# A change to a kernel

A Trainium2 kernel in raw Bass. Each change is traced through the code before it is run; then its result is given, and at the end why.

## The inputs

From the reference program:

~~~python
D_MODEL = 2048
BATCH = 1
SEQ = 256
DEPTH = 1
MIX_DIM = D_MODEL
RWKV_HEAD = 64
RWKV_DIM = MIX_DIM // 2
RWKV_HEADS = RWKV_DIM // RWKV_HEAD
RWKV_DECAY_LORA = max(32, int(round(1.8 * RWKV_DIM ** 0.5 / 32)) * 32)
RWKV_AAA_LORA = max(32, int(round(1.8 * RWKV_DIM ** 0.5 / 32)) * 32)
RWKV_MV_LORA = max(32, int(round(0.6 * RWKV_DIM ** 0.5 / 32)) * 32)
RWKV_GATE_LORA = max(32, int(round(0.6 * RWKV_DIM ** 0.8 / 32)) * 32)
RWKV_GN_EPS = RWKV_HEAD * 1e-5
RWKV_L2_EPS = 1e-12
GDN_HEAD = 128
GDN_V_DIM = MIX_DIM - RWKV_DIM
GDN_V_HEADS = GDN_V_DIM // GDN_HEAD
GDN_QK_HEADS = GDN_V_HEADS // 2
GDN_QK_DIM = GDN_QK_HEADS * GDN_HEAD
GDN_CONV = 4
GDN_CHUNK = 64
GDN_L2_EPS = 1e-6
GDN_NORM_EPS = 1e-6
D_FF = -(-8 * D_MODEL // (3 * 256)) * 256
NORM_EPS = 1e-5
N_RWKV_IN = 3 * RWKV_DIM + RWKV_DECAY_LORA + RWKV_AAA_LORA + RWKV_GATE_LORA
N_GDN_IN = 2 * GDN_QK_DIM + 2 * GDN_V_DIM + 2 * GDN_V_HEADS
N_IN = N_RWKV_IN + N_GDN_IN
N_MIXERS = 4
EPS = 1e-6
def setup_inputs(seed=0):
    out = dict(first_inputs(seed))
    for name, value in second_inputs(seed + 1).items():
        if name != "x":
            out[name + "_2"] = value
    return out
def setup_inputs(seed=0):
    import zlib
    import numpy as np
    out = dict(_drawn_inputs(seed))
    spreads = {}
    factors = {'rwkv_w_up': 25.684,
     'rwkv_a0': 2.918,
     'rwkv_k_k': 12.072,
     'rwkv_r_k': 2.847,
     'rwkv_ln_b': 5.388,
     'ffn_conv_b_2': 8.0}
    for name, (base, spread) in spreads.items():
        noise = np.random.default_rng([zlib.crc32(name.encode()), seed]).standard_normal(out[name].shape)
        drawn = base * np.exp(spread * noise) if base else spread * noise
        out[name] = __import__('jax').numpy.asarray(drawn.astype(out[name].dtype))
    for name, factor in factors.items():
        out[name] = (out[name] * factor).astype(out[name].dtype)
    return out
~~~

## The kernel

This version passes the check below. Parts that the changes do not touch are left out, as marked.

~~~python
from contextlib import ExitStack
import concourse.bass as bass
from concourse import mybir
F32 = mybir.dt.float32
F32R = mybir.dt.float32r
ALU = mybir.AluOpType
ACT = mybir.ActivationFunctionType
AX_X = mybir.AxisListType.X
P = 128
T = 256
D = 2048
KT = D // P
FT = 5632 // P
C = 64
NCH = T // C
NT = T // P
UNIT = 2048
RAW_SLOTS, HI_SLOTS = 4, 2
GROUP = 8
UG = KT // 2
R_DIM, R_HEADS, R_HEAD = 1024, 16, 64
PAIRS = R_HEADS // 2
# ... lines 23 to 27 left out
STATE_BANKS, O_BANKS, TURN_BANKS, Y_BANKS = (1, 5), (7, 4), (6, 3), (2, 6, 3, 2)
N_RWKV = 3360
DECAY_RATE = 0.6065306597126334
BESIDE = [(1, 1), (1, 3), (2, 1), (2, 3), (3, 1), (3, 3), (4, 1), (4, 2), (4, 3), (5, 1), (5, 2), (5, 3)]
FILLS = ["lbr"] * 8 + ["tok", "lkr", "tok"] * 4 + ["tok", "lkr"] * 4 + ["tm"] * 4
TP = 260
PAD = TP - T
LAST = 60
T_WA, T_G0, T_G1 = 0, 1, 2
T_R, T_K, T_V, T_GQ, T_GK, T_GV, T_Z = 3, 11, 19, 27, 31, 35, 43
NTILES = 51
# ... lines 39 to 45 left out
PACKS = [
    [("attn_norm_w", 16)],
    [("ffn_norm_w", 16), ("final_norm_w", 16), ("mix_norm_2", 16), ("ffn_norm_2", 16),
     ("gdn_norm_w", 1), ("fox_q_gain_2", 1), ("fox_k_gain_2", 1)],
    [("rwkv_mu", 27), ("rwkv_w0", 8), ("rwkv_a0", 8), ("rwkv_k_k", 8), ("rwkv_k_a", 8), ("rwkv_r_k", 8),
     ("rwkv_ln_w", 8), ("rwkv_ln_b", 8)],
# ... lines 52 to 54 left out
COL, _c = {}, 0
for _pack in PACKS:
    for _name, _rows in _pack:
        COL[_name] = _c
        _c += _rows
COL["mix_gain"] = _c
VEC_COLS = _c + 16
def build(nc, io, out):
    with ExitStack() as ctx:
        sems, counts = {}, {}
        after = dict(prob_normed=("r1_summed", 8), prob_made=("r1_out", 8), pt_turned=("u_summed", 8), pt_made=("u_out", 8),
                     att_summed=("s_summed", 6), score_max=("s_out", 6))
        def S(name):
            if name in after:
                name = after[name][0]
            if name not in sems:
                sems[name] = ctx.enter_context(nc.semaphore(name))
            return sems[name]
        def tick(ins, name, by=1):
            ins.then_inc(S(name), by)
            counts[name] = counts.get(name, 0) + by
            return counts[name]
        def waiter(engine):
            seen = {}
            def got(name, by=1):
                seen[name] = seen.get(name, after[name][1] if name in after else 0) + by
                engine.wait_ge(S(name), seen[name])
            return got
        def own(engine, name):
            engine.wait_ge(S(name), counts[name])
        def at(name, shape, offset, dt=F32):
            return nc.alloc_sbuf_tensor_at(name, shape, dt, offset=offset)
# ... lines 87 to 89 left out
        ident = at("ident", [P, P], o); o += 512
        ones = at("ones", [P, P], o); o += 512
        headones = at("headones", [P, P], o); o += 512
        rstd = at("rstd", [P, T], o); o += 1024
        vec = at("vec", [P, VEC_COLS], o); o += VEC_COLS * 4
        o = (o + 1023) // 1024 * 1024
        X = at("X", [P, KT, T], o); o += 16384
# ... lines 97 to 101 left out
        h0 = o
        H_ROWS = at("H_ROWS", [P, 2, KT * T + 128], h0, F32R); o += 33792
        r2 = o
# ... lines 105 to 108 left out
        upper2 = at("upper2", [P, 2, P], masks)
        upper, upper_eq = upper2[:, 0, :], upper2[:, 1, :]
        off = at("off", [P, 6, P], masks + 1024)
        chunk_go = at("chunk_go", [P, T], masks + 4096)
# ... lines 113 to 122 left out
        VPACK = at("VPACK", [P, len(PACKS), P], r2 + 16384)
        NSQ = at("NSQ", [P, KT, T], r2)
        PR = at("PR", [P, NTILES, TP], r2)
        a3 = r2 + 53056
# ... lines 127 to 137 stand in the diff
        BON = at("BON", [P, PAIRS, T], a3 + 24576)
        WA_UP = at("WA_UP", [P, R_DIM], a3 + 24576)
        EG = at("EG", [P, PAIRS, T], a3 + 32768)
        G_UP = at("G_UP", [P, 2, R_DIM], a3 + 40960)
        GATE = at("GATE", [P, PAIRS, T], a3 + 40960)
        VTOK = at("VTOK", [P, SLOTS, C], a3 + 32768)
        BTOK = at("BTOK", [P, SLOTS, C], r2 + T_V * TP * 4 + 16)
        packed = r2 + 1024
        upper2_c = at("upper2_c", [P, 2, C], packed)
        off_c = at("off_c", [P, 6, C], packed + 512)
        ident_c = at("ident_c", [P, C], h0 + 33280)
# ... lines 149 to 157 left out
        KTOK = at("KTOK", [P, SLOTS, C], w0 + 32768)
# ... lines 159 to 169 left out
        ROWS = at("ROWS", [P, T], a3 + 28672)
# ... lines 171 to 195 left out
        HID = at("HID", [P, 2, FT, T], r2, F32R)
        f0 = r2 + 2 * FT * T * 4
# ... lines 198 to 217 left out
        SC = at("SC", [P, 3, 384], r2 + 91136)
        PT = at("PT", [P, 2, 384], r2 + 95744)
# ... lines 220 to 226 stand in the diff
        fox = io["fox_w_in_2"][0]
        wup2 = io["ffn_w_up_2"][0]
        U_MISC1, U_IN = 0, 4
        U_OUT = U_IN + 6 * UG
# ... lines 231 to 236 left out
        U_DOWN2 = U_FFN2 + 11 * UG
        U_END = U_DOWN2 + FT
        N_MISC1, N_IN = 0, 8
        N_OUT = N_IN + 48
# ... lines 241 to 245 left out
        N_DOWN2 = N_FFN2 + 88
        N_END = N_DOWN2 + 16
        M_IN, M_OUT, M_FFN1, M_DOWN1, M_FOX, M_OUT2, M_FFN2, M_DOWN2 = 2, 44, 58, 135, 149, 191, 205, 282
        landed = [S(f"weights_landed_{i}") for i in range(RAW_SLOTS)]
        unit_used = S("unit_used")
        hi_made, lo_made = S("hi_made"), S("lo_made")
        bank_freed = S("bank_freed")
        tile_summed = S("tile_summed")
        FREE_UNITS, FREE_BANKS = RAW_SLOTS, 8
# ... lines 255 to 269 left out
        def _(sp):
# ... lines 271 to 343 left out
            sp.wait_ge(S("rows_made"), 1)
            sp.dma_start(rows_out[0:8, :], ROWS[32:40, :]).then_inc(S("row_kept"), 16)
# ... lines 346 to 352 stand in the diff
                    sp.dma_start(dst[64 * e:64 * e + 64], rows_e.unsqueeze(0).broadcast_to([64, G_QK, T]))\
                        .then_inc(S("rows_landed"), 16)
            sp.wait_ge(S("hr_inv"), 2)
            sp.dma_start(rows_out[16:24, :], rstd[0:8, :]).then_inc(S("row_kept"), 16)
            sp.wait_ge(S("row_kept"), 48)
            spread(INV_QK, 16, 8, "forget_rows")
            sp.wait_ge(S("y_summed"), 4)
            spread(QG, 0, 8)
            sp.wait_ge(S("wt_summed"), 4)
# ... lines 362 to 384 left out
            stream(U_OUT2, 2, lambda g, j: [
# ... lines 386 to 397 stand in the diff
                tick(nc.gpsimd.affine_select(out=dst, in_=dst, compare_op=op, fill=fill, base=base,
                                             pattern=pattern, channel_multiplier=mult), "pool_step")
                own(pool, "pool_step")
            tick(nc.gpsimd.memset(small[:, 66:67], 0.0), "pool_step")
            nc.gpsimd.memset(VPACK[:, 2, :], 0.0).then_inc(S("vpack_zeroed"), 1)
# ... lines 403 to 406 left out
            nc.gpsimd.memset(G_UP[:, 1, :], 0.0).then_inc(S("vpack_zeroed"), 1)
# ... lines 408 to 432 left out
            pool.sem_inc(S("masks_made"), 1)
            def presum(sq, n, left=1):
                while n > left:
                    n //= 2
                    tick(nc.gpsimd.tensor_tensor(sq[:, 0:n, :], sq[:, 0:n, :], sq[:, n:2 * n, :], ALU.add), "pool_step")
                    own(pool, "pool_step")
# ... lines 439 to 459 stand in the diff
                pool.wait_ge(S("lbr_out"), 2 * b + 2)
                s8 = slice(8 * b, 8 * b + 8)
                lt = LBR[:, s8, 0, :]
                tick(nc.gpsimd.tensor_tensor(TT[:, s8, :], lt, each(off_c[:, 0, :]), ALU.mult), "pool_step")
# ... lines 464 to 466 left out
                nc.gpsimd.tensor_tensor(LO[:, s8, :], lt, each(off_c[:, 1, :]), ALU.mult).then_inc(S("lo_started"), 1)
# ... lines 468 to 490 left out
        def _(act):
# ... lines 492 to 505 left out
            def summed(n0, f, u_end, g=None, nf=8, step=8):
                if f < nf - 1:
                    v = n0 // 8 * 7 + f + 1
                    act.wait_ge(tile_summed, v if g is None else g * 7 + v)
                else:
                    v = u_end + FREE_UNITS
                    act.wait_ge(unit_used, v if g is None else g * step + v)
            def group_phase(u0, groups, evac=None, n0=0):
                def rest(g):
                    for j in range(2, UG):
                        hi(u0 + j, g, UG)
                    hi(u0 + UG, g, UG)
                    if evac:
                        evac(g)
                    hi(u0 + UG + 1, g, UG)
                with act.Fori(0, groups) as g:
                    rest(g)
# ... lines 523 to 599 left out
                    root(0)
# ... lines 601 to 614 stand in the diff
                        got("softplus_abs")
                        A(RWK[32:40, 1, :], RWK[32:40, 1, :], ACT.Exp, scale=-1.0).then_inc(S("softplus_exp"), 1)
                    if (g, j) == (5, 4):
                        got("kq_made")
                        A(KSQ[:], KQ[:], ACT.Square).then_inc(S("hr_sq"), 1)
# ... lines 620 to 643 stand in the diff
                    .then_inc(S("gate_out"), 1)
# ... lines 645 to 649 left out
            A(k_left, COLS[:, :, 3, :], ACT.Exp).then_inc(S("cols_exp"), 1)
# ... lines 651 to 796 left out
            def down(u0, n0=None, last=False):
                b = u0
# ... lines 799 to 806 stand in the diff
                        h_tiles(2, range(4 * j, 4 * j + 4), n0)
                    elif not last:
                        if j == 2:
                            squares(SQA[0], 0, 8)
                        gained_squares(SQA[1], 0, range(4 * j - 8, 4 * j - 4))
                    hi(b + 2 + j)
                with act.Fori(0, 4) as i:
                    for j in range(4):
                        hi(b + 6 + j, i, 4)
                if last:
                    return
                hi(b + 22)
                hi(b + 23)
                act.wait_ge(S("half_summed"), 2)
                h_tiles(2, range(8, KT), n0)
# ... lines 822 to 877 left out
            for h in range(A_HEADS + 2):
                z = h % 2
                if h < A_HEADS:
                    got("score_max", 2)
                    for n, c0, w in ((0, 0, P), (1, P, T)):
                        A(SC[:, h % 3, c0:c0 + w], SC[:, h % 3, c0:c0 + w], ACT.Exp, scale=-1.0,
                          bias=AST[:, h % 3, n:n + 1], accum_out=AST[:, h % 3, 2 + n:3 + n]).then_inc(S("prob_made"), 1)
# ... lines 885 to 892 left out
            def tail_ffn2(g, j):
                if j == 1:
# ... lines 895 to 897 left out
                    for i in range(GROUP):
                        ins = A(conv_out(i), UC[:, i, 0:T], ACT.Identity, scale=conv_tap(g, 0, i),
                                bias=vec[:, bass.ds(g * 4 + (cb + (i % 2) * FT + i // 2), 1)])
# ... lines 901 to 904 left out
                elif j == 6:
                    act.wait_ge(S("hid_full"), g + 12)
# ... lines 907 to 915 stand in the diff
            def step(ins):
                tick(ins, "dve_step")
            def settle():
                own(dve, "dve_step")
            def lo(u_const, g=None, stepu=0):
                v = u_const + 1
                dve.wait_ge(hi_made, v if g is None else g * stepu + v)
                n = unit_cols(u_const)
                V.tensor_tensor(LOW[:, u_const % 4, 0:n], RAW[:, u_const % 4, 0:n],
                                HIW[:, u_const % 2, 0:n].bitcast(F32), ALU.subtract).then_inc(lo_made, 1)
            def summed(n7, f, u_end, g=None, nf=8, stepu=UG):
                if f < nf - 1:
                    v = n7 + f + 1
                    dve.wait_ge(tile_summed, v if g is None else g * 7 + v)
                else:
                    v = u_end + FREE_UNITS
                    dve.wait_ge(unit_used, v if g is None else g * stepu + v)
            def group_phase(u0, groups, evac):
                with dve.Fori(0, groups) as g:
                    for j in range(2, UG):
                        lo(u0 + j, g, UG)
                    lo(u0 + UG, g, UG)
                    evac(g)
                    lo(u0 + UG + 1, g, UG)
# ... lines 940 to 960 left out
            V.tensor_copy(vec[:, 0:KT], ps[0][:, 0:KT]).then_inc(S("vecs_made"), 1)
# ... lines 962 to 969 left out
            for q in range(4):
                dve.wait_ge(S("x_turned"), 5 + q)
                V.tensor_copy(X[:, 4 * q:4 * q + 4, P:T], ps[4 + q][:, :].rearrange("p (f t) -> p f t", f=4))\
                    .then_inc(S("x_second"), 1)
                first_low(q)
                h_low(0, (q,))
# ... lines 976 to 998 stand in the diff
                    dve.wait_ge(S("masks_made"), 1)
                    step(V.tensor_tensor(upper, upper, off[:, 5, :], ALU.mult))
                    step(V.tensor_tensor(upper_eq, upper_eq, off[:, 5, :], ALU.mult))
                    step(V.tensor_copy(headones[:], off[:, 5, :]))
                    settle()
                for i in levels:
                    inner = off[:, i - 1, :] if i else ident[:]
                    step(V.tensor_tensor(off[:, i, :], off[:, i, :], inner, ALU.subtract))
# ... lines 1007 to 1013 stand in the diff
                    scaled(PR[:, g * 8 + 3 + f, PAD:TP], f).then_inc(bank_freed, 1)
# ... lines 1015 to 1021 stand in the diff
                    if (g, j) == (0, 7):
# ... lines 1023 to 1054 left out
            def forget_gate(j):
# ... lines 1056 to 1068 left out
                if j == 6:
# ... lines 1070 to 1074 left out
                    step(V.tensor_tensor_scan(ROWS[g32, :], chunk_go[g32, :], RWK[g32, 0, :], 0.0, ALU.mult, ALU.add))
                    settle()
# ... lines 1077 to 1082 stand in the diff
                for j in range(2, UG + 2 if g < 5 else UG):
                    lo(U_IN + g * UG + j)
# ... lines 1085 to 1088 left out
                        shift_step(slot)
                    if 6 <= slot < 6 + PAIRS:
# ... lines 1091 to 1098 stand in the diff
                r = rstd[0:16] if buf is None else buf
                got("hr_sum")
                V.tensor_scalar(r, ps[b][0:16, 0:T], scale, eps, ALU.mult, ALU.add).then_inc(S("hr_var"), 1)
                if meanwhile:
                    meanwhile()
                got("hr_root")
# ... lines 1105 to 1130 stand in the diff
                if q < 3:
                    step(ins)
# ... lines 1133 to 1153 stand in the diff
                V.tensor_tensor(BON[:, 2 * q:2 * q + 2, :], pair_of(4 + q), Vf[:, 2 * q:2 * q + 2, :], ALU.mult)\
                    .then_inc(S("bonus_out"), 1)
# ... lines 1156 to 1266 left out
            V.tensor_scalar(rstd[0:16], ps[6][0:16, 0:T], 1.0, 1e-6, ALU.mult, ALU.add).then_inc(S("hr_var"), 1)
# ... lines 1268 to 1317 left out
                    V.tensor_scalar(vs, vs, 1.0 / R_HEAD, R_HEAD * 1e-5, ALU.mult, ALU.add).then_inc(S("hr_var"), 1)
# ... lines 1319 to 1369 left out
                V.tensor_scalar(MS[:, c, :], MS[:, c, :], 1.0 / P, 1e-6, ALU.mult, ALU.add).then_inc(S("hr_var"), 1)
# ... lines 1371 to 1454 left out
            def down(u0, m0, last=False):
                b = u0
                with dve.Fori(0, 4) as i:
                    for j in range(4):
                        lo(b + 6 + j, i, 4)
                lo(b + 22)
                residual(m0, b + 22, 0)
                lo(b + 23)
                b = u0 + FT // 2
                for j in range(4):
                    if not last and j < 2:
                        h_low(2, range(4 * j, 4 * j + 4))
                    lo(b + 2 + j)
                with dve.Fori(0, 4) as i:
                    for j in range(4):
                        lo(b + 6 + j, i, 4)
                if not last:
                    lo(b + 22)
                residual(m0 + 7, b + 22, 1)
                if not last:
                    lo(b + 23)
                    h_low(2, range(8, KT))
            lo(U_OUT + 1)
            out_phase(U_OUT, M_OUT, 1)
            dve.sem_inc(S("hid_made"), 1)
# ... lines 1480 to 1651 left out
            def tail_ffn2(g, j):
# ... lines 1653 to 1664 left out
                elif j == 7:
                    dve.wait_ge(S("hid_hi"), g + 12)
                    V.tensor_tensor(HID[:, 1, bass.ds(g * 4, 4), :], YV[:],
                                    HID[:, 0, bass.ds(g * 4, 4), :].bitcast(F32), ALU.subtract)\
# ... lines 1669 to 1689 stand in the diff
                    if parts and f == 0:
                        pe.wait_ge(*((S("part_lo"), kk + 1) if kk < 3 else (lo_made, 1)))
                    if h_wait is not None and f == 0:
                        if isinstance(h_wait, tuple):
                            if kk == 0:
                                pe.wait_ge(*h_wait)
                        else:
                            pe.wait_ge(S("h_made"), h_wait + k + 1)
                    if beside is not None and (kk, f) == (len(tiles) - 1, 0):
                        beside()
                    if held is not None and (kk, f) == (0, held[0]):
                        pe.wait_ge(*held[1:])
                    if misc and (kk, f) == (0, MISC_BANK):
                        pe.wait_ge(S("bias_made"), 1)
# ... lines 1704 to 1709 stand in the diff
                    start, stop = first and kk == 0, last and kk == len(tiles) - 1
                    o_ = ps[f + bank0][:, 0:T]
# ... lines 1712 to 1714 left out
                    if kk == len(tiles) - 1 and f == nf - 1:
                        i.then_inc(unit_used, 1)
                    elif stop:
                        i.then_inc(tile_summed, 1)
            def plain(kk, f):
# ... lines 1720 to 1722 left out
            def group_phase(u0, n0, groups, wcol=plain, h_wait={}):
                with pe.Fori(0, groups) as g:
                    for j in range(UG):
                        unit(u0 + j, [2 * j, 2 * j + 1], GROUP, wcol, j == 0, j == UG - 1, g, UG, n0, h_wait=h_wait.get(j))
            def square_sums_out(k, pairs):
                pe.wait_ge(S("squares_presummed"), sum((1, 1, 2, 1)[:k + 1]))
# ... lines 1729 to 1731 left out
            def first_group(u0, n0, k, pairs, wcol=plain):
                for j in range(UG):
                    unit(u0 + j, [2 * j, 2 * j + 1], GROUP, wcol, j == 0, j == UG - 1, n0=n0, h_wait=KT * k,
# ... lines 1735 to 1746 stand in the diff
                                 hcol=lambda part, k: HID[:, part, bass.ds(i * 8 + k, 1), :])
                    for j in range(18, 22):
                        unit(b + j, [2 * j, 2 * j + 1], GROUP, plain, last=j == 21,
                             hcol=lambda part, k: HID[:, part, k, :], h_wait=(S("hid_made"), made0 + 11))
            pe.sem_inc(unit_used, FREE_UNITS)
            pe.wait_ge(S("ident_made"), 1)
            for n in range(NT):
                if n == 1:
                    pe.wait_ge(S("y_stored"), 16)
                    pe.wait_ge(S("x_first"), 1)
                    nc.tensor.transpose(ps[0][:, 0:KT], VPACK[0:KT, 0, :], ident[0:KT, 0:KT]).then_inc(S("vecs_turned"), 1)
                pe.wait_ge(S(f"x_landed_{n}"), 16)
                for q in range(4):
                    for i in range(4):
                        f = 4 * q + i
                        ins = nc.tensor.transpose(ps[4 * n + q][:, i * P:(i + 1) * P], XIN[:, n, f * P:(f + 1) * P],
# ... lines 1763 to 1818 stand in the diff
            picks = ident[:].rearrange("p (r y a e) -> p e r y a", r=4, y=4, a=G_QK)
# ... lines 1820 to 1823 left out
            ins.then_inc(S("cols_turned"), 1)
# ... lines 1825 to 1834 stand in the diff
                for t in range(PAIRS):
# ... lines 1836 to 2162 left out
                    mix(h - 2)
            got("att_made", 2)
# ... lines 2165 to 2178 stand in the diff
    from concourse.bass_utils import run_bass_kernel_spmd
    nc = bacc.Bacc("TRN2", target_bir_lowering=False, num_devices=1)
# ... lines 2181 to 2188 left out
~~~

## The check

Each version is built for the chip and then run in the instruction-level simulator with its race detector on. The run must end, and the outputs must be finite and agree with the reference within bounds. A version can fail by a data race, a semaphore race, a deadlock, NaN or inf, wrong values, a read of memory that it has not written, or a refusal by the build. The simulator fills memory that was never written with NaN and refuses most reads of bytes that still belong to an earlier tile.

## Change 1, to the kernel above

~~~diff
--- before.py
+++ after.py
@@ -127,11 +127,12 @@
         SQ0 = at("SQ0", [P, KT, T], a3)
         KQ = at("KQ", [P, PAIRS, T], a3)
         KSQ = at("KSQ", [P, PAIRS, T], a3 + 8192)
-        SHIFT = at("SHIFT", [P, 2, 3, T], a3 + 16384)
-        GS = at("GS", [P, PAIRS, T], h0)
+        SHIFT = at("SHIFT", [P, 2, 3, T], r2 + T_Z * TP * 4 + 16)
         ENG = at("ENG", [P, PAIRS, T], h0 + 8192)
         KK = at("KK", [P, PAIRS, T], h0 + 16384)
-        TMP = at("TMP", [P, PAIRS, T], h0 + 24576)
+        RATE = PR[:, T_Z:T_Z + PAIRS, PAD:TP]
+        BON_A = at("BON_A", [P, 4, T], a3 + 24576)
+        BON_B = at("BON_B", [P, 4, T], h0 + 24576)
         AR = at("AR", [P, PAIRS, 2, T], a3)
         BH = at("BH", [P, PAIRS, T], a3 + 16384)
         YT = at("YT", [P, NCH, PAIRS, C], a3 + 16384)
@@ -220,7 +221,8 @@
         FW = at("FW", [P, 3, T], r2 + 98816)
         f_in = slice(96, 128)
         AST = at("AST", [P, 3, 8], r2 + 101888)
-        OUTT = at("OUTT", [P, NT, D], r2)
+        OUT_A = at("OUT_A", [P, NT, D // 2], f0)
+        OUT_B = at("OUT_B", [P, NT, D // 2], r2)
         ps = [ctx.enter_context(nc.psum_tensor(f"ps{i}", [P, 512], F32)) for i in range(8)]
         rows_out = nc.dram_tensor("rows_out", (48, T), F32, kind="Internal").ap()
         w_in, w_out = io["w_in"][0], io["w_out"][0]
@@ -346,7 +348,7 @@
             sp.wait_ge(S("beta_made"), 1)
             sp.dma_start(rows_out[8:16, :], ROWS[64:72, :]).then_inc(S("row_kept"), 16)
             sp.wait_ge(S("row_kept"), 32)
-            sp.wait_ge(S("w_lora"), 1)
+            sp.wait_ge(unit_used, U_OUT + FREE_UNITS)
             for dst, r0 in ((GROW, 0), (BETA, 8)):
                 for e in range(2):
                     rows_e = rows_out[r0:r0 + 8, :].rearrange("(a e) t -> e a t", e=2)[e]
@@ -386,12 +388,15 @@
                 fox_out[(2 * j + i) * P:(2 * j + i + 1) * P, bass.ds(g * 1024, 1024)] for i in range(2)])
             stream_gate_up(U_FFN2, gate_up(wup2, wup2, FT * P))
             stream_down(U_DOWN2, io["ffn_w_down_2"][0])
+            tokens_out = out[0].rearrange("(n p) c -> p n c", p=P)
+            sp.wait_ge(S("y_early"), GROUP)
             for n in range(NT):
-                for q in range(4):
-                    sp.wait_ge(S(f"y_tokens_{n}"), q + 1)
-                    sp.dma_start(out[0, n * P:(n + 1) * P, q * 512:(q + 1) * 512],
-                                 OUTT[:, n, q * 512:(q + 1) * 512]).then_inc(S("y_stored"), 16)
-            sp.wait_ge(S("y_stored"), 16 * 4 * NT + 16)
+                sp.dma_start(tokens_out[:, n, 0:D // 2], OUT_A[:, n, :]).then_inc(S("y_stored"), 16)
+            for q in range(4):
+                sp.wait_ge(S(f"y_late_{q % 2}"), q // 2 + 1)
+                sp.dma_start(tokens_out[:, :, D // 2 + q * T:D // 2 + (q + 1) * T], OUT_B[:, :, q * T:(q + 1) * T])\
+                    .then_inc(S("y_stored"), 16)
+            sp.wait_ge(S("y_stored"), 16 * (1 + NT + 4))
         @block.gpsimd
         def _(pool):
             def sel(dst, pattern, base, mult, op=ALU.is_ge, fill=0.0):
@@ -439,21 +444,11 @@
             def both(sq_a, sq_b):
                 nc.gpsimd.tensor_tensor(sq_a[:, 0, :], sq_a[:, 0, :], sq_b[:, 0, :], ALU.add)\
                     .then_inc(S("squares_presummed"), 1)
+            pool.wait_ge(S("squared"), 2)
+            presum(SQ0[:, 0:8, :], 8)
             pool.wait_ge(S("squared"), 4)
-            presum(SQ0, KT)
-            pool.sem_inc(S("squares_presummed"), 1)
-            pool.wait_ge(S("decay_exp"), 2)
-            pool.wait_ge(S("rate_read"), 1)
-            nc.gpsimd.tensor_tensor(BH[:], BH[:], ENG[:], ALU.mult).then_inc(S("rate_grown"), 1)
-            pool.wait_ge(S("bonus_terms"), 1)
-            pool.wait_ge(S("hr_bc_read"), 1)
-            tick(nc.gpsimd.tensor_tensor(AR[:, :, 1, :], PR[:, T_R:T_R + PAIRS, PAD:TP], EG[:], ALU.mult), "pool_step")
-            own(pool, "pool_step")
-            pool.wait_ge(S("gate_out"), 1)
-            for packed_m, m in ((upper2_c, upper2), (off_c, off), (ident_c[:].unsqueeze(1), ident[:].unsqueeze(1))):
-                tick(nc.gpsimd.tensor_tensor(packed_m[:, :, :], m[:, :, 0:C], m[:, :, C:P], ALU.add), "pool_step")
-            own(pool, "pool_step")
-            pool.sem_inc(S("r_hat_made"), 1)
+            presum(SQ0[:, 8:16, :], 8)
+            both(SQ0[:, 0:8, :], SQ0[:, 8:16, :])
             def each(m):
                 return m.unsqueeze(1).broadcast_to([P, PAIRS, C])
             for b in range(NCH):
@@ -601,14 +596,26 @@
             for g in (1, 2):
                 for j in range(2, UG + 2):
                     hi(U_IN + g * UG + j)
+            def lora_read(banks):
+                for b in banks:
+                    act.wait_ge(S("lora_made"), b + 1)
+                    for dst, half, bias in ((EG, 0, "rwkv_w0"), (BH, 1, "rwkv_a0")):
+                        c = COL[bias] + b
+                        ins = A(dst[:, b, :], ps[b][:, half * T:(half + 1) * T], ACT.Sigmoid, bias=vec[:, c:c + 1])
+                    ins.then_inc(S("lora_read"), 1)
             for g in (3, 4, 5):
                 for j in range(2, UG + 2 if g < 5 else UG):
                     hi(U_IN + g * UG + j)
+                    if (g, j) == (3, UG):
+                        lora_read(range(0, 4))
+                    if (g, j) == (3, UG + 1):
+                        lora_read(range(4, GROUP))
                     if (g, j) == (3, 6):
                         got("lowrank_shifted")
                         A(PR[0:64, T_WA, PAD:TP], PR[0:64, T_WA, PAD:TP], ACT.Tanh)
                         A(PR[0:32, T_G1, PAD:TP], PR[0:32, T_G1, PAD:TP], ACT.Sigmoid)
                         A(PR[:, T_G0, PAD:TP], PR[:, T_G0, PAD:TP], ACT.Sigmoid).then_inc(S("lowrank_ready"), 1)
+                        A(ROWS[64:72, :], PR[64:72, T_G1, PAD:TP], ACT.Sigmoid).then_inc(S("beta_made"), 1)
                     if (g, j) == (5, 3):
                         got("smalls_landed", 48)
                         A(a_log, a_log, ACT.Exp)
@@ -620,24 +627,15 @@
                     if (g, j) == (5, 5):
                         got("softplus_plus1")
                         A(RWK[32:40, 1, :], RWK[32:40, 1, :], ACT.Ln).then_inc(S("softplus_ln"), 1)
-                    if (g, j) == (5, 7):
-                        A(ROWS[64:72, :], PR[64:72, T_G1, PAD:TP], ACT.Sigmoid).then_inc(S("beta_made"), 1)
             def head_root(buf=None):
                 got("hr_var")
                 r = rstd[0:16] if buf is None else buf
                 A(r, r, ACT.Sqrt).then_inc(S("hr_root"), 1)
-            for name, dst, bias in (("w_lora", EG, "rwkv_w0"), ("a_lora", BH, "rwkv_a0")):
-                for t in range(PAIRS):
-                    if t % 2 == 0:
-                        got(name)
-                    b = (0 if dst is EG else 4) + t // 2
-                    c = COL[bias] + t
-                    ins = A(dst[:, t, :], ps[b][:, (t % 2) * T:(t % 2 + 1) * T], ACT.Sigmoid, bias=vec[:, c:c + 1])
-                ins.then_inc(S(f"{name}_sigmoid"), 1)
+            act.wait_ge(unit_used, U_OUT + FREE_UNITS)
+            got("decay_summed")
+            A(ENG[:], EG[:], ACT.Exp, scale=DECAY_RATE).then_inc(S("decay_exp"), 1)
             head_root()
-            got("decay_summed")
-            A(EG[:], GS[:], ACT.Exp, scale=-DECAY_RATE).then_inc(S("decay_exp"), 1)
-            A(ENG[:], GS[:], ACT.Exp, scale=DECAY_RATE).then_inc(S("decay_exp"), 1)
+            A(EG[:], EG[:], ACT.Exp, scale=-DECAY_RATE).then_inc(S("decay_exp"), 1)
             got("gate_summed")
             for q in range(4):
                 A(GATE[:, 2 * q:2 * q + 2, :], ps[4 + q][:, :].rearrange("p (a t) -> p a t", a=2), ACT.Copy)\
@@ -799,8 +797,17 @@
                 with act.Fori(0, 4) as i:
                     for j in range(4):
                         hi(b + 6 + j, i, 4)
+                def early_out(fs):
+                    for f in fs:
+                        act.wait_ge(S("half_turned"), f + 1)
+                        A(OUT_A[:, :, f * P:(f + 1) * P], ps[f][:, T:2 * T].rearrange("p (n t) -> p n t", n=NT), ACT.Copy)\
+                            .then_inc(S("y_early"), 1)
                 hi(b + 22)
+                if last:
+                    early_out(range(0, 4))
                 hi(b + 23)
+                if last:
+                    early_out(range(4, GROUP))
                 b = u0 + FT // 2
                 for j in range(4):
                     if not last and j < 2:
@@ -907,9 +914,10 @@
                     A(HID[:, 0, bass.ds(g * 4, 4), :], YV[:], ACT.Copy).then_inc(S("hid_hi"), 1)
             ffn_phase(U_FFN2, tail_ffn2, 3)
             down(U_DOWN2, last=True)
-            for q in range(4):
-                got("turned_a")
-                A(OUTT[:, 0, q * 512:(q + 1) * 512], ps[q][:, :], ACT.Copy).then_inc(S("y_tokens_0"), 1)
+            for q in (0, 2):
+                act.wait_ge(S("turned_a"), q + 1)
+                A(OUT_B[:, :, q * T:(q + 1) * T], ps[q][:, :].rearrange("p (n t) -> p n t", n=NT), ACT.Copy)\
+                    .then_inc(S(f"y_late_{q % 2}"), 1)
         @block.vector
         def _(dve):
             V = nc.vector
@@ -976,23 +984,24 @@
             for q in range(1, 4):
                 lo(q)
                 h_low(0, range(4 * q, 4 * q + 4))
+            lo(4)
+            for f in range(3):
+                summed(0, f, U_IN, nf=3)
+                V.tensor_copy(PR[:, f, PAD:TP], ps[f][:, 0:T]).then_inc(bank_freed, 1)
             c0 = KT
+            dve.wait_ge(S("vecs_turned"), len(PACKS))
             for i, pack in list(enumerate(PACKS))[1:]:
                 r = sum(n for _, n in pack)
                 b = 3 + (i - 1) % 5
-                dve.wait_ge(S("vecs_turned"), i + 1)
                 V.tensor_copy(vec[:, c0:c0 + r], ps[b][:, (i // 6) * P:(i // 6) * P + r])\
                     .then_inc(S("vecs_made"), 1)
                 c0 += r
             dve.wait_ge(S("vecs_made"), len(PACKS))
+            dve.sem_inc(bank_freed, 5)
             fw, mw = COL["final_norm_w"], COL["mix_norm_2"]
             step(V.tensor_tensor(vec[:, COL["mix_gain"]:COL["mix_gain"] + KT], vec[:, fw:fw + KT], vec[:, mw:mw + KT],
                                  ALU.mult))
             step(V.memset(PR[:, :, 0:PAD], 0.0))
-            lo(4)
-            for f in range(3):
-                summed(0, f, U_IN, nf=3)
-                V.tensor_copy(PR[:, f, PAD:TP], ps[f][:, 0:T]).then_inc(bank_freed, 6 if f == 2 else 1)
             lo(5)
             def make_masks(levels):
                 if 5 in levels:
@@ -1007,7 +1016,6 @@
                     settle()
                     step(V.tensor_tensor(off[:, i, :], off[:, i, :], upper, ALU.mult))
                 settle()
-            make_masks((5, 4, 3))
             def evac_in(g):
                 for f in range(GROUP):
                     summed(2, f, U_IN + UG, g)
@@ -1015,7 +1023,9 @@
             for g in range(3):
                 for j in range(2, UG + 2):
                     lo(U_IN + g * UG + j)
-                    if (g, j) == (0, 2):
+                    if (g, j) == (1, 2):
+                        make_masks((5, 4, 3))
+                    if (g, j) == (1, 5):
                         make_masks((2, 1, 0))
                     if (g, j) == (0, 6):
                         variance(0, 1e-5)
@@ -1077,6 +1087,31 @@
                     gc = ROWS[g32, :].rearrange("p (c j) -> p c j", j=C)
                     V.tensor_tensor(ROWS[96:104, :].rearrange("p (c j) -> p c j", j=C),
                                     gc[:, :, C - 1:C].broadcast_to([8, NCH, C]), gc, ALU.subtract).then_inc(S("rows_made"), 1)
+            def decay_step(t0):
+                dve.wait_ge(S("lora_read"), PAIRS)
+                for t in (t0, t0 + 1):
+                    ins = V.tensor_tensor_scan(EG[:, t, :], chunk_go[:], EG[:, t, :], 0.0, ALU.mult, ALU.add)
+                if t0 == PAIRS - 2:
+                    ins.then_inc(S("decay_summed"), 1)
+            def bonus_terms(dst, t0, ts):
+                for t in ts:
+                    c = COL["rwkv_r_k"] + t
+                    ins = V.scalar_tensor_tensor(dst[:, t - t0, :], Rf[:, t, :], vec[:, c:c + 1], Kf[:, t, :],
+                                                 ALU.mult, ALU.mult)
+                return ins
+            def rate_step(j):
+                if j == 3:
+                    settle()
+                    for t in range(PAIRS):
+                        c = COL["rwkv_k_a"] + t
+                        ins = V.tensor_scalar(RATE[:, t, :], BH[:, t, :], 1.0, vec[:, c:c + 1], ALU.subtract, ALU.mult)
+                    step(ins)
+                if j == 5:
+                    settle()
+                    step(V.scalar_tensor_tensor(Kf, RATE, 1.0, Kf, ALU.add, ALU.mult))
+                if j == 7:
+                    settle()
+                    step(bonus_terms(BON_A, 0, range(0, 4)))
             dve.wait_ge(bank_freed, N_IN + 24 + FREE_BANKS)
             slot = 0
             for g in (3, 4, 5):
@@ -1091,8 +1126,11 @@
                         kq_step(slot - 6)
                     if slot == 0:
                         step(V.memset(ROWS[:], 0.0))
+                    if g == 4 and 4 <= j <= 7:
+                        decay_step(2 * j - 8)
                     if g == 5:
                         forget_gate(j)
+                        rate_step(j)
                     slot += 1
             evac_in(5)
             def head_rsqrt(scale, eps, meanwhile=None, buf=None, b=0):
@@ -1105,26 +1143,15 @@
                 V.reciprocal(r, r).then_inc(S("hr_inv"), 1)
             def pair_of(b):
                 return ps[b][:, :].rearrange("p (a t) -> p a t", a=2)
-            got("w_lora_sigmoid")
-            for t in range(PAIRS):
-                ins = V.tensor_tensor_scan(GS[:, t, :], chunk_go[:], EG[:, t, :], 0.0, ALU.mult, ALU.add)
-            ins.then_inc(S("decay_summed"), 1)
-            def rates():
-                got("a_lora_sigmoid")
-                for t in range(PAIRS):
-                    c = COL["rwkv_k_a"] + t
-                    ins = V.tensor_scalar(TMP[:, t, :], BH[:, t, :], 1.0, vec[:, c:c + 1], ALU.subtract, ALU.mult)
-                ins.then_inc(S("rate_read"), 1)
-                got("rate_read")
-                step(V.scalar_tensor_tensor(Kf, TMP[:], 1.0, Kf, ALU.add, ALU.mult))
-                settle()
-            head_rsqrt(1.0, 1e-12, rates)
-            for t in range(PAIRS):
-                c = COL["rwkv_r_k"] + t
-                ins = V.scalar_tensor_tensor(TMP[:, t, :], Rf[:, t, :], vec[:, c:c + 1], Kf[:, t, :],
-                                             ALU.mult, ALU.mult)
-            ins.then_inc(S("bonus_terms"), 1)
+            dve.wait_ge(unit_used, U_OUT + FREE_UNITS)
+            bonus_terms(BON_B, 4, (4, 5))
+            def rest_of_bonus():
+                bonus_terms(BON_B, 4, (6, 7)).then_inc(S("bonus_terms"), 1)
+            head_rsqrt(1.0, 1e-12, rest_of_bonus)
             got("bonus_terms")
+            got("decay_exp")
+            step(V.tensor_tensor(Kf, Kf, ENG[:], ALU.mult))
+            step(V.tensor_tensor(BH[:], BH[:], ENG[:], ALU.mult))
             for q in range(4):
                 got("hr_bc")
                 ins = V.tensor_tensor(KK[:, 2 * q:2 * q + 2, :], KQ[:, 2 * q:2 * q + 2, :], pair_of(q), ALU.mult)
@@ -1133,21 +1160,21 @@
                 else:
                     ins.then_inc(S("hr_bc_read"), 1)
             got("hr_bc_read")
-            got("decay_exp", 2)
+            settle()
+            step(V.tensor_tensor(BH[:], BH[:], KK[:], ALU.mult))
+            got("decay_exp")
             step(V.tensor_copy(small[:, 0:32], EG[:].rearrange("p t (c j) -> p (t c) j", j=C)[:, :, C - 1]))
-            step(V.tensor_tensor(Kf, Kf, ENG[:], ALU.mult))
+            step(V.scalar_tensor_tensor(AR[:, :, 0, 1:T], KK[:, :, 1:T], -1.0, EG[:, :, 0:T - 1], ALU.mult, ALU.mult))
             settle()
-            got("rate_grown")
-            step(V.tensor_tensor(BH[:], BH[:], KK[:], ALU.mult))
-            for t in range(PAIRS):
-                a_t = AR[:, t, 0, :].rearrange("p (c j) -> p c j", j=C)
-                kk_t = KK[:, t, :].rearrange("p (c j) -> p c j", j=C)
-                eg_t = EG[:, t, :].rearrange("p (c j) -> p c j", j=C)
-                V.scalar_tensor_tensor(a_t[:, :, 1:C], kk_t[:, :, 1:C], -1.0, eg_t[:, :, 0:C - 1], ALU.mult, ALU.mult)
-                ins = V.tensor_scalar(a_t[:, :, 0:1], kk_t[:, :, 0:1], -1.0, None, ALU.mult)
-            step(ins)
+            firsts, kk_firsts = (m.rearrange("p t (c j) -> p t c j", j=C)[:, :, :, 0] for m in (AR[:, :, 0, :], KK[:]))
+            step(V.tensor_scalar(firsts, kk_firsts, -1.0, None, ALU.mult))
+            step(V.tensor_tensor(AR[:, :, 1, :], Rf, EG[:], ALU.mult))
             settle()
             dve.sem_inc(S("hats_made"), 1)
+            got("gate_out", 4)
+            for packed_m, m in ((upper2_c, upper2), (off_c, off), (ident_c[:].unsqueeze(1), ident[:].unsqueeze(1))):
+                step(V.tensor_tensor(packed_m[:, :, :], m[:, :, 0:C], m[:, :, C:P], ALU.add))
+            settle()
             dve.wait_ge(S("row_kept"), 32)
             for q in range(4):
                 got("heads_summed")
@@ -1669,21 +1696,22 @@
                         .then_inc(S("hid_made"), 1)
             ffn_phase(U_FFN2, evac_ffn2, tail_ffn2, 3, 1e-6)
             down(U_DOWN2, M_DOWN2, last=True)
-            for q in range(4):
-                got("turned_v")
-                V.tensor_copy(OUTT[:, 1, q * 512:(q + 1) * 512], ps[4 + q][:, :]).then_inc(S("y_tokens_1"), 1)
+            for q in (1, 3):
+                dve.wait_ge(S("turned_a"), q + 1)
+                V.tensor_copy(OUT_B[:, :, q * T:(q + 1) * T], ps[q][:, :].rearrange("p (n t) -> p n t", n=NT))\
+                    .then_inc(S(f"y_late_{q % 2}"), 1)
         @block.tensor
         def _(pe):
             mm = nc.tensor.matmul
             def h_in(part, k):
                 return H(part, k, k + 1)[:, 0, :]
             def unit(u, tiles, nf, wcol, first=False, last=False, g=None, step=0, n0=None, hcol=h_in, h_wait=None,
-                     beside=None, held=None, bank0=0, misc=False, parts=False):
+                     beside=None, held=None, bank0=0, misc=False, in_front=None, parts=False):
                 v = u + 1
                 if not parts:
                     pe.wait_ge(lo_made, v if g is None else g * step + v)
                 order = [(kk, f) for kk in range(len(tiles)) for f in range(nf)]
-                if held is not None:
+                if held is not None or in_front is not None:
                     order = [(kk, f) for f in range(nf) for kk in range(len(tiles))]
                 for kk, f in order:
                     k = tiles[kk]
@@ -1704,6 +1732,8 @@
                     if first and kk == 0:
                         bv = n0 + f + 1 - 8 + FREE_BANKS
                         pe.wait_ge(bank_freed, bv if g is None else g * 8 + bv)
+                        if in_front is not None:
+                            in_front(f)
                     c = wcol(kk, f)
                     hi_w, lo_w = HIW[:, u % 2, c:c + P], LOW[:, u % 4, c:c + P]
                     h_hi, h_lo = hcol(0, k), hcol(1, k)
@@ -1735,12 +1765,20 @@
                          held=(pairs[0][0], S("sum_out"), k + 1) if j == 5 else None)
                     if j == 4:
                         square_sums_out(k, pairs)
-            def down(u0, n0, made0):
+            def half_turned(f):
+                for b in range(4) if f == 0 else range(f + 3, min(f + 4, GROUP)):
+                    pe.wait_ge(bank_freed, N_END - 2 * GROUP + b + 1 + FREE_BANKS)
+                    for n in range(NT):
+                        ins = nc.tensor.transpose(ps[b][:, T + n * P:T + (n + 1) * P], X[:, b, n * P:(n + 1) * P], ident[:])
+                    ins.then_inc(S("half_turned"), 1)
+                pe.wait_ge(S("y_early"), f + 1)
+            def down(u0, n0, made0, last=False):
                 for half in range(2):
                     b = u0 + half * (FT // 2)
                     for j in range(2):
                         unit(b + j, [2 * j, 2 * j + 1], GROUP, plain, j == 0, n0=n0 + 8 * half,
-                             hcol=lambda part, k: HID[:, part, k, :], h_wait=(S("hid_made"), made0 + 10))
+                             hcol=lambda part, k: HID[:, part, k, :], h_wait=(S("hid_made"), made0 + 10),
+                             in_front=half_turned if last and half else None)
                     with pe.Fori(0, 4) as i:
                         for j in range(4):
                             unit(b + 2 + j, [4 + 2 * j, 5 + 2 * j], GROUP, plain, g=i, step=4,
@@ -1763,56 +1801,63 @@
                                                   ident[:])
                     ins.then_inc(S("x_turned"), 1)
             for j in range(4):
-                if j == 3:
-                    pe.wait_ge(S("vecs_landed"), counts["vecs_landed"])
-                    for i, pack in list(enumerate(PACKS))[1:]:
-                        r = sum(n for _, n in pack)
-                        b = 3 + (i - 1) % 5
-                        if i <= 5 and b > 3:
-                            pe.wait_ge(S("x_second"), b - 3)
-                        if i > 5:
-                            pe.wait_ge(S("vecs_made"), i - 4)
-                        nc.tensor.transpose(ps[b][:, (i // 6) * P:(i // 6) * P + r], VPACK[0:r, i, :],
-                                            ident[0:r, 0:r]).then_inc(S("vecs_turned"), 1)
                 unit(j, [4 * j + i for i in range(4)], 3, lambda kk, f: kk * 384 + f * P, j == 0, j == 3,
                      n0=N_MISC1, h_wait=0, parts=j == 0)
+            pe.wait_ge(S("vecs_landed"), counts["vecs_landed"])
+            for i, pack in list(enumerate(PACKS))[1:]:
+                r = sum(n for _, n in pack)
+                b = 3 + (i - 1) % 5
+                if i <= 5 and b > 3:
+                    pe.wait_ge(S("x_second"), b - 3)
+                nc.tensor.transpose(ps[b][:, (i // 6) * P:(i // 6) * P + r], VPACK[0:r, i, :],
+                                    ident[0:r, 0:r]).then_inc(S("vecs_turned"), 1)
             first_group(U_IN, N_IN, 0, ((SUM_BANK, SQ0[:, 0, :]),))
-            group_phase(U_IN + UG, N_IN + 8, 5)
+            group_phase(U_IN + UG, N_IN + 8, 3)
             got = waiter(pe)
-            got("loras_landed", 64)
-            got("lowrank_ready")
-            for name, r, b0 in (("w_lora", slice(0, 64), 0), ("a_lora", slice(64, 128), 4)):
-                for t in range(PAIRS):
-                    pe.wait_ge(bank_freed, N_OUT - 8 + b0 + t // 2 + 1 + FREE_BANKS)
-                    ins = mm(ps[b0 + t // 2][:, (t % 2) * T:(t % 2 + 1) * T], WA_UP[r, t * P:(t + 1) * P],
-                             PR[r, T_WA, PAD:TP], start=True, stop=True)
-                    if t % 2:
-                        ins.then_inc(S(name), 1)
+            def lora_pairs(f):
+                if f == 0:
+                    got("loras_landed", 64)
+                    got("lowrank_ready")
+                for b in range(4) if f == 0 else (f + 3,):
+                    if b < GROUP:
+                        pe.wait_ge(bank_freed, N_IN + 24 + b + 1 + FREE_BANKS)
+                        mm(ps[b][:, 0:T], WA_UP[0:64, b * P:(b + 1) * P], PR[0:64, T_WA, PAD:TP],
+                           start=True, stop=True).then_inc(S("decay_lora"), 1)
+                    if 0 < b <= GROUP:
+                        pe.wait_ge(S("decay_lora"), b)
+                        mm(ps[b - 1][:, T:2 * T], WA_UP[64:128, (b - 1) * P:b * P], PR[64:128, T_WA, PAD:TP],
+                           start=True, stop=True).then_inc(S("lora_made"), 1)
+                pe.wait_ge(S("lora_read"), f + 1)
+            for j in range(UG):
+                unit(U_IN + 4 * UG + j, [2 * j, 2 * j + 1], GROUP, plain, j == 0, j == UG - 1, n0=N_IN + 32,
+                     in_front=lora_pairs if j == 0 else None)
+            group_phase(U_IN + 5 * UG, N_IN + 40, 1)
             def square_sums(src, tiles, sel, width, b0=0):
                 got("hr_sq")
                 for f in range(tiles):
                     c = 15 - f * width - (width - 1)
                     ins = mm(ps[b0][0:16, 0:T], sel[:, c:c + 16], src[:, f, :], start=f == 0, stop=f == tiles - 1)
                 ins.then_inc(S("hr_sum"), 1)
-            def spread_inverse(tiles, width):
-                for f in range(tiles):
-                    n = P // width
-                    for e in range(width):
-                        h = f * width + e
-                        ins = mm(ps[f // 2][e * n:(e + 1) * n, (f % 2) * T:(f % 2 + 1) * T],
-                                 ident[:, h:h + 1].broadcast_to([P, n]), rstd[:], start=True, stop=True)
+            def spread_inverse():
+                for f in range(PAIRS):
+                    for e in range(2):
+                        ins = mm(ps[f // 2][e * C:(e + 1) * C, (f % 2) * T:(f % 2 + 1) * T],
+                                 ident[:, 2 * f + e:2 * f + e + 1].broadcast_to([P, C]), rstd[:], start=True, stop=True)
                     if f % 2:
                         ins.then_inc(S("hr_bc"), 1)
-            got("w_lora_sigmoid")
+            def gates(ts):
+                for t in ts:
+                    o_ = ps[4 + t // 2][:, (t % 2) * T:(t % 2 + 1) * T]
+                    mm(o_, G_UP[:, 0, t * P:(t + 1) * P], PR[:, T_G0, PAD:TP], start=True, stop=False)
+                    ins = mm(o_, G_UP[:, 1, t * P:(t + 1) * P], PR[:, T_G1, PAD:TP], start=False, stop=True)
+                return ins
+            pe.wait_ge(bank_freed, N_OUT - 8 + 1 + FREE_BANKS)
             square_sums(KSQ, PAIRS, sel2, 2)
+            pe.wait_ge(bank_freed, N_OUT + FREE_BANKS)
+            gates(range(0, 4))
             got("hr_inv")
-            spread_inverse(PAIRS, 2)
-            got("a_lora_sigmoid")
-            for t in range(PAIRS):
-                o_ = ps[4 + t // 2][:, (t % 2) * T:(t % 2 + 1) * T]
-                mm(o_, G_UP[:, 0, t * P:(t + 1) * P], PR[:, T_G0, PAD:TP], start=True, stop=False)
-                ins = mm(o_, G_UP[:, 1, t * P:(t + 1) * P], PR[:, T_G1, PAD:TP], start=False, stop=True)
-            ins.then_inc(S("gate_summed"), 1)
+            spread_inverse()
+            gates(range(4, PAIRS)).then_inc(S("gate_summed"), 1)
             got("rows_made")
             got("beta_made")
             got("hr_bc_read")
@@ -1825,10 +1870,10 @@
             got("bonus_terms")
             for q in range(4):
                 got("gate_out")
-                mm(ps[4 + q][:, :], headones[:], TMP[:, 2 * q:2 * q + 2, :], start=True, stop=True)\
+                terms = (BON_A, BON_B)[q // 2][:, 2 * q % 4:2 * q % 4 + 2, :]
+                mm(ps[4 + q][:, :], headones[:], terms, start=True, stop=True)\
                     .then_inc(S("heads_summed"), 1)
             got("hats_made")
-            got("r_hat_made")
             got("cols_made")
             halves_of = (slice(0, C), slice(C, P))
             def chunk_tokens(dst, src, c):
@@ -2165,14 +2210,14 @@
             group_phase(U_OUT2, N_OUT2, 2)
             first_group(U_FFN2, N_FFN2, 3, ((SUM_BANK, NSQ[:, 0, :]),), gate_up_col)
             group_phase(U_FFN2 + UG, N_FFN2 + 8, 10, gate_up_col)
-            down(U_DOWN2, N_DOWN2, 12)
-            pe.wait_ge(bank_freed, N_END + FREE_BANKS)
-            for n in range(NT):
-                for q in range(4):
-                    for i in range(4):
-                        ins = nc.tensor.transpose(ps[4 * n + q][:, i * P:(i + 1) * P],
-                                                  X[:, 4 * q + i, n * P:(n + 1) * P], ident[:])
-                    ins.then_inc(S("turned_v" if n else "turned_a"), 1)
+            down(U_DOWN2, N_DOWN2, 12, last=True)
+            for q in range(4):
+                pe.wait_ge(bank_freed, N_END - GROUP + 2 * q + 2 + FREE_BANKS)
+                for n in range(NT):
+                    for i in range(2):
+                        ins = nc.tensor.transpose(ps[q][:, (2 * n + i) * P:(2 * n + i + 1) * P],
+                                                  X[:, GROUP + 2 * q + i, n * P:(n + 1) * P], ident[:])
+                ins.then_inc(S("turned_a"), 1)
 def kernel(**inputs):
     import numpy as np
     import concourse.bacc as bacc
~~~

### Trace

1. Hunks in diff order.
- Layout: `SHIFT` moves into PR tiles 43.. (T_Z). `GS` and `TMP` go. `RATE`, `BON_A` (a3+24576) and `BON_B` (h0+24576) arrive.
- `OUTT` becomes `OUT_A` (f0) and `OUT_B` (r2).
- SP: the `w_lora` wait becomes `unit_used`, and the output DMAs are regrouped.
- Pool: the presum is split, and the rate, r_hat and packing work is removed.
- ACT: `lora_read` runs at g=3, beta sigmoid moves to (3,6), exp works in place on `EG`, and `early_out` is new.
- DVE: the vec copies come after `lo(4)`, masks move to g=1, and `decay_step`, `rate_step`, packing and `y_late` are new.
- PE: `in_front`, `half_turned`, `lora_pairs`, `gates`; vec transposes follow the misc units.

2. Sizes. `SHIFT` is 2*3*256*4 = 6144 bytes from r2+44736, ending at r2+50880, while PR ends at r2+53040. It crosses the zeroed pads of tiles 44 to 48. Are those pads read? They belong to Z, and no printed line reads a Z pad. Group 5 writes tiles 3+40..50 in `evac_in(5)`, after the slot loop. RATE is first written at slot 15. With 27 shifted tiles, shifting should be over before that; the exact bound is on a left-out line.

3. Startup. PE runs units 0..3 in banks 0..2, then transposes packs into banks 3..7. DVE runs `lo(4)`, then `summed(0, 2, U_IN, nf=3)`, which needs unit_used 8, met once PE ends unit 3. The first group needs bank_freed 9, 10, 11 for f=0..2 (initial 8 plus three copies) and 12 for f=3. The `dve.sem_inc(bank_freed, 5)` supplies that after `vecs_made` is waited at its full value, so the reads of banks 3..7 are finished. The dropped `vecs_made` wait on PE is safe because DVE reads none before `vecs_turned` is full. VPACK lies under the PR pads, and the pad memset follows the same wait. Whether ACT waits for vecs before `hi(4)` is left out.

4. Pool presum. `squared` 2 opens tiles 0..7 and `squared` 4 the rest. Each halving ends in `own`, and `both` gives the one increment that `sum((1,1,2,1)[:1])` asks for. Which tiles the second `squared` covers is left out.

5. `lora_pairs`.
- f=0: decay products 0..3 go to `[0:T]` of banks 0..3, and a-products 0..2 to the other half; lora_made reaches 3. Then PE waits lora_read 1.
- f=1: bank 4 decay, a3, lora_made 4. f=4: bank 7, a6, lora_made 7. f=5: a7, lora_made 8.
- Main matmuls touch bank f only after lora_read f+1.
- The two products use row tiles 0..63 and 64..127 in one bank. The Trainium skill's PSUM page warns that different row tiles may not access one bank together. `pe.wait_ge(S("decay_lora"), b)` stands before each second product, so they do not overlap.
- bank_freed N_IN+24+b+9 is exactly group 3's release of bank b.

6. Can ACT and PE lock here? ACT does hi(U_IN+32), reads 0..3, hi(U_IN+33), reads 4..7. PE needs lora_read 5 inside unit U_IN+32. hi(U_IN+33) reuses the HIW slot of U_IN+31, already consumed. DVE evacuates group 3 without needing these reads, as the group pattern places evac before the last lo. DVE's first lora_read wait is at (4,4), after both. No cycle. The queue position of the lora DMAs is left out.

7. Beta moved early: `A(ROWS[64:72, :], ...)` at (3,6) against DVE's `V.memset(ROWS[:], 0.0)` at slot 0, which is emitted after `shift_step(0)`. Is `lowrank_shifted` alone too early? Possibly, but another chain exists. hi(U_IN+30) overwrites HIW slot 0, used by U_IN+28. Reuse requires that unit consumed by PE, which waited for DVE's lo(U_IN+28), emitted at j=4 after the memset. VectorE is strict FIFO, so the memset has ended; two HI slots close this.

8. New tenants at a3. BH (a3+16384) no longer meets SHIFT. EG at a3+32768 is written by ACT in g=3 and scanned in place by DVE after lora_read 8. `BON_A` covers exactly the 4096 bytes of WA_UP; its write at (5,7) follows lora_read 8, which follows every lora product. It ends where ROWS begins.

9. `rate_step`: j=3 settles and writes RATE; j=5 settles and updates Kf; j=7 settles and writes BON_A. KQ steps end at slot 13, before Kf changes at slot 17. `BON_B`, ENG and KK lie over H, and both DVE and ACT first wait unit_used U_OUT+4. SP's substituted wait gives the same protection. PE's `bonus_terms` wait covers BON_A too, since it is an earlier DVE write. Slices `2*q % 4` give 0,2,0,2.

10. Head phase. ACT makes ENG before overwriting EG; DVE takes decay_exp 1 for ENG and 2 for EG. Kf and BH are multiplied after the bonus reads. AR overlays KQ and KSQ, but hr_sum and hr_bc_read end their readers. Chunk-first columns are overwritten after `settle()`, giving -kk as before. Square sums wait bank 0; gates wait all banks; `hr_inv` orders DVE's read of bank 0 before the spread.

11. Packing goes over PR tiles T_WA..T_G1, of which the gates read T_G0 and T_G1. `got("gate_out", 4)` follows gate_summed, so they are done. But `hats_made` is now incremented before packing, and PE's `r_hat_made` wait is gone. Who protects `ident_c`? PE still waits `cols_made`; no printed DVE line before packing increments it. Its producer is left out, so whether it covers the packing is open.

12. Tail. `half_turned(0)` turns banks 0..3 into `[T:2T]`, f=1 bank 4, f=4 bank 7. Each waits bank_freed N_DOWN2+b+9, that bank's half 0 release. A start flag clears bits over the whole bank, but the transpose precedes that bank's group, and y_early f+1 precedes its first matmul. ACT order hi(22), 0..3, hi(23), 4..7: hi(23) reuses the slot of unit 21, consumed already. No lock. OUT_A is 8192 bytes just past HID; hid_made orders the conv buffers' users first.

13. Late half: q waits residual banks 2q and 2q+1, then fills bank q, already free. OUT_B overwrites HID after all matmuls, since they complete in order. y_late_0 serves q=0,2 and y_late_1 q=1,3, each with one producer. Final 16*(1+2+4)=112 matches.

14. Weighing: no fault follows from printed lines. The riskiest access is the early beta write into ROWS, closed by HIW reuse through lo(U_IN+28). Left-out places (the cols_made producer, lora load order, ACT's vec waits) carry the remaining risk. The forecast is that the version should pass.

Verdict before the run: it passes the check (chance of passing: 77 in 100).

### Result

The version failed with a data race.

~~~text
RaceCondition: Single-core race (core 0)
WRITE(rstd_52) without proper synchronization with prior op READ(rstd_52) which is DVE instruction #249, but this WRITE is only synchronized with DVE instructions through #242.
Prior Instruction I-3684 : DVE TensorTensor wait:S[unit_used]>=56 out=[dt.float32@PR_67_set+13004:[[13260, 128], [1, 256]]] in=[dt.float32@ps7_set:[[512, 128], [1, 256]], dt.float32@rstd_52_set:[[256, 128], [1, 256]]] op=AluOpType.mult  update:S[bank_freed]++1
Current Instruction I-3689 : DVE TensorScalarPtr wait:S[hr_sum]>=1 out=[dt.float32@rstd_52_set:[[256, 16], [1, 256]]] in=[dt.float32@ps0_set:[[512, 16], [1, 256]], 1, 0.000000000001] op0=AluOpType.mult reverse0=False op1=AluOpType.add reverse1=False apply_transpose=False is_tensor_scalar_addr=False is_scalar_tensor_tensor=False is_tensor_tensor_scan=False negate_second_output=False  update:S[hr_var]++1
~~~

## Trying a fix

DVE #249 is the last `scaled` of `evac_in(5)`: it reads ps7 and all of `rstd`. The current write is the first `V.tensor_scalar` in `head_rsqrt`, into `rstd[0:16]`. Its wait on `hr_sum` covers DVE only through #242, the evacuation of bank 0, because PE now starts `square_sums` after `N_OUT - 8 + 1 + FREE_BANKS`. The change removed the longer wait, `got("w_lora_sigmoid")`, and DVE issue order alone does not protect its own earlier read. DVE must wait for all eight releases before the write; waiting there leaves PE's early square sums in place. A similar pair stands on ACT: `ENG` is made by reading `EG`, then `EG` is overwritten, with only `hr_var` between them, which does not depend on that read.

~~~diff
--- before.py
+++ after.py
@@ -636,4 +636,5 @@
             A(ENG[:], EG[:], ACT.Exp, scale=DECAY_RATE).then_inc(S("decay_exp"), 1)
             head_root()
+            act.wait_ge(S("decay_exp"), 1)
             A(EG[:], EG[:], ACT.Exp, scale=-DECAY_RATE).then_inc(S("decay_exp"), 1)
             got("gate_summed")
@@ -1148,4 +1149,5 @@
             def rest_of_bonus():
                 bonus_terms(BON_B, 4, (6, 7)).then_inc(S("bonus_terms"), 1)
+            dve.wait_ge(bank_freed, N_OUT + FREE_BANKS)
             head_rsqrt(1.0, 1e-12, rest_of_bonus)
             got("bonus_terms")
~~~

`N_OUT + FREE_BANKS` is the count PE already uses for the last release of group 5, so DVE's wait covers #249 and cannot block on later work. ACT's wait for the first `decay_exp` ends its read of `EG` before the overwrite. Both awaited increments are issued earlier by the waiting engine, so no deadlock follows. The remaining risk is a later fault that this stop hid, likely in the packing, whose `cols_made` producer is left out, or in the output tail. Chance of passing: 77 in 100.

The patched version deadlocked.

~~~text
DeadlockException: Deadlock detected!
simulate(): machine quiescent with 53 timeline(s) still parked — deadlock:
  core 0 I-1520: parked on SemWait { wait: SyncWait { sync_type: semaphore, id: 122, ant_name: Some("wt_summed"), wait_mode: sem_ge_imm, wait_value: Some(4), wait_reg: None }, receive_overhead_ns: 35 }
  core 0 I-1524: parked on DeviceAcquire { device: Engine { engine: Pool, component: WAIT_STAGE }, role: OTHER, parts: DeviceParts { mask: 65535, mode: 0 } }
  core 0 I-1858: parked on SemWait { wait: SyncWait { sync_type: semaphore, id: 169, ant_name: Some("gam_diff"), wait_mode: sem_ge_imm, wait_value: Some(1), wait_reg: None }, receive_overhead_ns: 8 }
  core 0 I-1860: parked on DeviceAcquire { device: Engine { engine: Activation, component: WAIT_STAGE }, role: OTHER, parts: DeviceParts { mask: 65535, mode: 0 } }
[cut]
~~~

### A second try, on top of the first

The race on `rstd` is gone; a deadlock it hid now shows. The message is cut: it shows waits for `wt_summed` at 4 and `gam_diff` at 1, while the parked DVE and PE waits do not appear. The printed slip that fits is the change's new `got("gate_out", 4)` before the packing. `got` adds to DVE's running total, and ACT raises `gate_out` only four times. Any later DVE `got("gate_out", ...)`, likely where left-out lines read `GATE`, would then ask for more than 4, up to 8, and DVE would stop before the work that the shown waits need. Other printed `got` totals, `decay_exp` included, still match their increments. The packing needs an absolute wait that leaves DVE's total untouched; left-out consumers then ask for their old counts.

~~~diff
--- before.py
+++ after.py
@@ -1174,5 +1174,5 @@
             settle()
             dve.sem_inc(S("hats_made"), 1)
-            got("gate_out", 4)
+            dve.wait_ge(S("gate_out"), 4)
             for packed_m, m in ((upper2_c, upper2), (off_c, off), (ident_c[:].unsqueeze(1), ident[:].unsqueeze(1))):
                 step(V.tensor_tensor(packed_m[:, :, :], m[:, :, 0:C], m[:, :, C:P], ALU.add))
~~~

The absolute wait still holds the packing until all four gate copies are done, hence after the gate products, and a later DVE `got("gate_out", ...)` counts from zero as it did before the change. No increment or total elsewhere moves. The main risk is that the later consumer rests on left-out lines, so the deadlock may have another source; the packing's readers and the output tail, likely still unexercised, could also hide a fault. Chance of passing: 68 in 100.

The patched version passed the check.

The run confirms both cures: the race is gone, and changing the `gate_out` line alone ended the deadlock (not run on a chip). Its later consumer was a guess. `got("w_lora_sigmoid")` was not "the longer wait": it covered banks 0 to 3; the `a_lora` products covered all eight. For the ACT wait, the printed lines show no other semaphore path from that read of `EG` to the overwrite. PE's full wait before `square_sums` would also do, giving up its early start.

## Why change 1 failed

Here the check wants a wait that covers the earlier read, or an explicit drain, before the overwrite, even though both are DVE instructions; the first message shows this. Before the change the `a_lora` products, which PE ran before `square_sums`, waited for the release of every bank, so `hr_sum` carried all eight reads of `rstd`.

The second rule is that of `got`: it waits for a running total kept per engine, while `wait_ge` takes an absolute value and leaves that total alone. A new `got` therefore raises what every later `got` of that name on that engine asks for. The last run bears this out.

On a chip harm from the race is unlikely: the Trainium skill's PSUM page says VectorE is strict FIFO, and by its VectorE page one intervening DVE op removed even the measured stale read-after-write. Here two `bonus_terms` instructions stand between, and the hazard is only a write after a read. Not run on a chip.

The trace in hindsight. Step 10 went wrong. It wrote "Square sums wait bank 0; gates wait all banks" and had the decisive fact, but tested it only for PSUM bank 0. It never asked who last read `rstd` before `head_rsqrt` writes it.

The removed block would have shown it. The last `a_lora` product waited for `bank_freed` at `N_OUT - 8 + 4 + 3 + 1 + FREE_BANKS`, which is `N_OUT + FREE_BANKS`. Step 9's `unit_used` wait guards the H region, not DVE's own reads.

Step 14's "no fault follows from printed lines" did not clear this pair: the read of `rstd` in `scaled` is on a left-out line, which its list of left-out places misses. Step 11 rightly took `got("gate_out", 4)` as a wait for the gate products but did not ask about its counter. The later DVE consumer is not printed, so that step could have named only a risk; the deadlock, and its end in the patched version, show that the risk was real.

To carry over. When a moved, narrowed or removed wait feeds a semaphore that a later writer relies on, recount what it still covers for every buffer that writer touches, including reads by the writer's own engine such as `rstd` here. When a wait keeps a running total, as `got` does, recount the later waits on that name too.
